# A change to a kernel

A Trainium2 kernel in raw Bass. Each change is traced through the code before it is run; then its result is given, and at the end why.

## The inputs

From the reference program:

~~~python
D_MODEL = 1024
BATCH = 1
SEQ = 256
DEPTH = 1
DEC_BATCH = 8
DEC_SEQ = 16
PAST_LEN = 128
CHUNK = 64
ATT_HEADS = 16
ATT_HEAD_DIM = 64
ATT_KV_HEADS = 4
ATT_WIDTH = ATT_HEADS * ATT_HEAD_DIM
KV_WIDTH = ATT_KV_HEADS * ATT_HEAD_DIM
IDX_HEADS = 4
IDX_DIM = 64
TOPK_MAX = 256
Q_BLOCK = 128
ROPE_THETA = 500000.0
ROPE_FRACTION = 4
SSM_D_INNER = 2 * D_MODEL
SSM_HEAD_DIM = 64
SSM_HEADS = SSM_D_INNER // SSM_HEAD_DIM
SSM_GROUPS = 4
SSM_D_STATE = 128
CONV_WIDTH = 4
CONV_DIM = SSM_D_INNER + 2 * SSM_GROUPS * SSM_D_STATE
N_BRANCHES = 2
IN_SPLITS = (ATT_WIDTH, KV_WIDTH, KV_WIDTH, IDX_HEADS * IDX_DIM, IDX_DIM, IDX_HEADS,
             SSM_D_INNER, CONV_DIM, SSM_HEADS, N_BRANCHES * D_MODEL)
IN_DIM = sum(IN_SPLITS)
PEER_HEADS = 8
PEER_NKEYS = 128
PEER_EXPERTS = PEER_NKEYS * PEER_NKEYS
PEER_QDIM = 256
PEER_TOPK = 16
PEER_BLOCK = 256
DN_ALPHA = (2.0 * DEPTH) ** 0.25
DN_BETA = (8.0 * DEPTH) ** -0.25
LN_EPS = 1e-5
RMS_EPS = 1e-5
NEG_INF = -1e30
~~~

The reference program's inputs, by name, type and shape:

~~~text
x_prompt: float32 [1, 256, 1024]
x_sample: float32 [8, 16, 1024]
cache_k: float32 [1, 8, 128, 4, 64]
cache_v: float32 [1, 8, 128, 4, 64]
cache_kidx: float32 [1, 8, 128, 64]
state_conv: float32 [1, 8, 3, 3072]
state_ssm: float32 [1, 8, 32, 64, 128]
w_in: float32 [1, 1024, 9060]
b_gate: float32 [1, 2048]
conv_w: float32 [1, 4, 3072]
conv_b: float32 [1, 3072]
dt_bias: float32 [1, 32]
a_log: float32 [1, 32]
d_skip: float32 [1, 32]
ssm_norm_w: float32 [1, 2048]
w_attn_br: float32 [1, 1024, 1024]
w_ssm_br: float32 [1, 2048, 1024]
w_out: float32 [1, 1024, 1024]
ln1_g: float32 [1, 1024]
ln1_b: float32 [1, 1024]
peer_wq: float32 [1, 1024, 2048]
peer_keys1: float32 [1, 128, 128]
peer_keys2: float32 [1, 128, 128]
peer_u: float32 [1, 16384, 1024]
peer_v: float32 [1, 16384, 1024]
ln2_g: float32 [1, 1024]
ln2_b: float32 [1, 1024]
~~~

## The kernel

This version passes the check below. Parts that the changes do not touch are left out, as marked.

~~~python
from contextlib import ExitStack, contextmanager
import numpy as np
import concourse.bass as bass
from concourse import mybir
from concourse.alu_op_type import AluOpType as ALU
ACT = mybir.ActivationFunctionType
F32 = mybir.dt.float32
U32 = mybir.dt.uint32
AX_X = mybir.AxisListType.X
ds = bass.ds
P = 128
D = 1024
KC = D // P
TILES = 3
TOK = TILES * P
SEQ, DEC_B, DEC_S, PAST = 256, 8, 16, 128
HEADS, HD, KVH, REP = 16, 64, 4, 4
# ... lines 18 to 20 left out
DI, SH, G, N = 2048, 32, 4, 128
CONV, CW = 3072, 4
CC = CONV // P
PH, NK, PTOP = 8, 128, 16
# ... lines 25 to 28 left out
LOG_SCALE = HD ** -0.5
# ... lines 30 to 33 left out
O_GATE = O_DT + SH
SEG = DEC_S + CW - 1
ROWS = DEC_B * (CW - 1) + CW + 1
VR, SR = 4, 2
WB = 2
RING = 3
SLOTS = RING * WB
# ... lines 41 to 53 stand in the diff
    t = np.arange(P)
    parts = {}
    parts["ident"] = np.eye(P)
    stream = t // DEC_S
# ... lines 58 to 77 left out
    half = rd // 2
    inv = np.float32(500000.0) ** (-(np.arange(half, dtype=np.float32) * np.float32(2)) / np.float32(rd))
    pos = np.stack([t, P + t, PAST + t % DEC_S], 1).astype(np.float32)
# ... lines 81 to 85 left out
    at, cols = 0, []
# ... lines 87 to 93 left out
class Steps:
    def __init__(self, tick, limit, places):
        self.tick, self.limit, self.places, self.n, self.seen = tick, limit, places, 0, []
    def run(self, times):
        for _ in range(times):
# ... lines 99 to 101 left out
    def at(self, place):
        share = self.places(place)
        self.run(share[self.seen.count(place) % len(share)])
        self.seen.append(place)
# ... lines 106 to 109 left out
class Count:
    def __init__(self, sem, start=0, step=1):
        self.sem, self.n, self.step = sem, start, step
# ... lines 113 to 116 left out
    def take(self, eng):
        self.n += 1
        eng.wait_ge(self.sem, self.n * self.step)
    def upto(self, eng):
        eng.wait_ge(self.sem, self.n * self.step)
class Own:
    def __init__(self, eng, sem):
        self.eng, self.step = eng, Count(sem)
        self.last = self.step
    def __call__(self, ins, signal=None):
        self.last = self.step if signal is None else signal
# ... lines 128 to 132 left out
        self.n, self.t, self.streams, self.first = n, TILE[n], TILE[n] == 2, n == 0
# ... lines 134 to 136 left out
def build(nc, a, out, where):
    ctx = ExitStack()
    with ctx:
# ... lines 140 to 144 left out
        def const(name):
            at, shape = where[name]
# ... lines 147 to 150 left out
        ident, tri, same, adm, nadm, id64 = (const(k) for k in ("ident", "tri", "same", "adm", "nadm", "id64"))
        blk, par, parcol, pair, cos, sin, iota = (const(k) for k in ("blk", "par", "parcol", "pair", "cos", "sin", "iota"))
# ... lines 153 to 155 left out
        headp = sb("headp", 3 * SH)
# ... lines 157 to 161 left out
        BIG = sb("BIG", LAY + CARRY + PEER + KEPT)
        big = [0]
        def take(words):
            v = BIG[:, big[0]:big[0] + words]
            big[0] += words
            return v
        xT = take(KC * P).rearrange("p (k t) -> p k t", k=KC)
        C, YD, B, Z, GX, W = take(CC * P), take(3584), take(2048), take(2048), take(2048), take(4864)
# ... lines 170 to 177 left out
        gate = take(TILES * P)
# ... lines 179 to 183 left out
        xc = C.rearrange("p (c t) -> p c t", c=CC)
        yTv = C[:, 0:2048].rearrange("p (k t) -> p k t", k=16)
        sc, cand = C[:, 0:2048], C[:, 2048:3072]
        ya, attnT, xbt = YD[:, 0:D], YD[:, D:2 * D].rearrange("p (k t) -> p k t", k=KC), YD[:, D:D + 2560]
        tails, qp = YD[:, 0:3072], YD[:, 0:2048]
        qkv = y = B
        x2, ln2 = B[:, D:2 * D], B.rearrange("p (a n) -> p a n", a=2)
        qT = Z.rearrange("p (c t) -> p c t", c=16)
        x1 = GX[:, 0:D]
# ... lines 193 to 199 stand in the diff
            big[0] = zone
            if q.streams:
                q.xraw2 = take(CC * q.raw)
                big[0] = zone
                q.kT = take(5 * P).rearrange("p (v t) -> p v t", v=5)
                q.own = slice(0, P)
                q.kcT = take(5 * 512).rearrange("p (v j s) -> p v j s", v=5, j=4)
            else:
                q.xraw2 = take(CC * q.raw)
                big[0] = zone
                q.kT, q.own = carried_k, slice(q.t * P, q.t * P + P)
            q.xraw = q.xraw2.rearrange("p (c t) -> p c t", c=CC)
            q.qn = take(512).rearrange("p (r t) -> p r t", r=REP)
# ... lines 213 to 219 stand in the diff
            q.PT = take(1024).rearrange("p (h r t) -> p h r t", h=2, r=REP)
            if q.streams:
                q.qm = take(512).rearrange("p (r t) -> p r t", r=REP)
                q.tail = take(CC * q.nrow).rearrange("p (c j) -> p c j", c=CC)
                far = [take(D) for _ in range(2)]
# ... lines 225 to 227 left out
                q.rtmp = [take(160) for _ in range(4)]
            else:
                assert big[0] <= LAY
                q.rtmp = [W[:, 3200 + 160 * i:3360 + 160 * i] for i in range(4)]
            big[0] = zone
            q.xdt = [take(512) for _ in range(2)]
            q.xdtd = [take(512) for _ in range(2)]
# ... lines 235 to 260 left out
        ts16 = tiny(128).rearrange("p (h k) -> p h k", h=PH)
        pos, phi = tiny(128, U32), tiny(128, U32)
        phf, e1, e2 = tiny(128), tiny(128), tiny(128)
        room[0] = [small[:, :], 0]
        s8 = tiny(8)
        dtr, dtv, dta, dtu, dtw, av = (tiny(SH) for _ in range(6))
        acs, ex = tiny(2 * SH), tiny(3 * SH)
        negA = tiny(SH)
# ... lines 269 to 279 left out
        sb_filled, sb_drained = sem("s_bank_filled"), sem("s_bank_drained")
        dve_step = sem("dve_step")
        fill_done, fill_kept = sem("sample_fill_done"), sem("sample_fill_kept")
        conv_done, silu_done, tails_ready = sem("conv_done"), sem("silu_done"), sem("tails_ready")
        rope_done, cache_in = sem("rope_done"), sem("cache_in")
# ... lines 285 to 287 left out
        dt_e, dt_v = sem("dt_steps_by_act"), sem("dt_steps_by_dve")
        a_ready, sum_ready, ex_ready = sem("a_ready"), sem("sums_ready"), sem("decays_ready")
        gates_ready = sem("gates_ready")
# ... lines 291 to 299 left out
        keys_in, score_e, score_v = sem("keys_in"), sem("ts_shifted"), sem("ts_exp")
        idx_ready = sem("idx_ready")
# ... lines 302 to 306 left out
        before, nv, ns = {}, 0, 0
        for q in passes:
# ... lines 309 to 311 left out
            for name, v, w in [("x", 0, 2), ("conv", 0, CONVS), ("rows", 3 * q.first, 0), ("dt", 0, 1), ("qkv", 0, 4),
# ... lines 313 to 317 left out
                nv, ns = nv + v, ns + w
# ... lines 319 to 322 left out
        def _(sp):
            def load_x(q, dst, done):
                src = a["x_sample"].rearrange("b s n -> (b s) n") if q.streams else a["x_prompt"][0][q.t * P:(q.t + 1) * P]
                sp.dma_start(dst, src).then_inc(done, 16)
# ... lines 327 to 331 left out
            def load(source, released):
                for h in range(2):
                    b = count[0] % 4
                    count[0] += 1
                    if free[b] is not None:
                        sp.wait_ge(*free[b])
                    sp.dma_start(wbuf[b], source[:, HALF * h:HALF * h + HALF, :]).then_inc(w_in_sem[b], 16)
# ... lines 339 to 345 left out
            def old_state(c):
                sp.dma_start(passes[0].sst[c % STATES], old[c]).then_inc(old_in[c % STATES], 16)
            def store_new_rows(q):
                t = q.t
                if t != 0:
                    sp.wait_ge(sb_drained, SR + before[q.n, "attention"][1])
                    dst = out["s_conv"][0].rearrange("b j n -> (b j) n") if t == 2 else out["p_conv"][0, 0]
                    sp.dma_start(dst, tails[0:q.nrow, :]).then_inc(tails_out[q.n], 16)
                sp.wait_ge(rope_done, q.n + 1)
                for name, o, n in (("k", O_K, 256), ("v", O_V, 256), ("kidx", O_KI, 64)):
# ... lines 356 to 361 left out
                    sp.dma_start(dst, qkv[:, o:o + n]).then_inc(kv_out[q.n], 16)
            sp.dma_start(ident, a["table"][:, 0:P]).then_inc(const_in, 16)
            load_x(passes[0], x1, x_in[0])
            for q in passes:
                n = q.n
                at = {name: before[n, name] for name in ("conv", "qkv", "z", "ya", "ym", "out", "wq")}
                for i in range(CONVS):
                    load(wtile(w_in, O_XBC + 512 * i), (sb_filled, at["conv"][1] + i + 1))
                    if q.first and i == 1:
                        sp.dma_start(rowsin[0:24, :], a["state_conv"][0].rearrange("b j n -> (b j) n")).then_inc(rows_in, 16)
                        sp.dma_start(rowsin[24:28, :], a["conv_w"][0]).then_inc(rows_in, 16)
                        sp.dma_start(rowsin[28:29, :], a["conv_b"]).then_inc(rows_in, 16)
                        sp.dma_start(normin[0:16, :], a["ssm_norm_w"][0].rearrange("(c p) -> c p", p=P)).then_inc(rows_in, 16)
                    if q.first and i == 4:
                        sp.dma_start(cst[:, P:], a["table"][:, P:]).then_inc(const_in, 16)
# ... lines 377 to 387 stand in the diff
                    sp.dma_start(q.keys2[:, 1, :], a["peer_keys2"][0]).then_inc(keys_in, 16)
                for j in range(8):
                    if q.first and j == 2:
# ... lines 391 to 393 left out
                    load(wtile(w_in, O_Z + 512 * j if j < 4 else O_GATE + 512 * (j - 4)),
                         (fill_done, j + 1) if q.first else (sb_filled, at["z"][1] + j + 1))
                for b in range(2):
                    load(wtile(a["w_attn_br"][0], 512 * b), (vb_filled, at["ya"][0] + b + 1))
                if not q.first:
                    store_new_rows(q)
                for i in range(2):
# ... lines 401 to 405 left out
                    if q.first:
                        sp.wait_ge(vb_filled, before[n, "ssd"][0])
                        for c in range(SOON, STATES):
                            old_state(c)
                        for c in range(16):
                            sp.wait_ge(new_ready, 2 * (c + 1))
                            sp.dma_start(new[c], q.sst[c % STATES]).then_inc(new_out[c % STATES], 16)
                            if 1 <= c and c - 1 + STATES < 16:
                                k = (c - 1) % STATES
                                sp.wait_ge(new_out[k], 16 * ((c - 1) // STATES + 1))
                                old_state(c - 1 + STATES)
                        for k in range(STATES):
                            sp.wait_ge(new_out[k], 16 * (16 // STATES))
                    if q.t == 1:
                        sp.wait_ge(sb_drained, SR + before[n, "yT"][1])
                        sp.dma_start(out["p_ssm"][0, 0].rearrange("(c h) q n -> (h q) c n", h=2),
                                     pso.rearrange("p (c n) -> p c n", c=16)).then_inc(pso_out, 16)
                    sp.wait_ge(y_done, n + 1)
                    for k, name in enumerate(("ln1_g", "ln1_b")):
                        sp.dma_start(ln1[:, k, :], a[name][0].partition_broadcast(P)).then_inc(ln1_in[n], 16)
                    sp.wait_ge(sb_filled, before[n, "ym"][1])
# ... lines 427 to 429 left out
                if n + 1 < TILES:
                    sp.wait_ge(mixed_ready, 2 * (n + 1))
# ... lines 432 to 434 left out
            sp.wait_ge(h_ready, TILES)
            for i, name in enumerate(("ln2_g", "ln2_b")):
                sp.dma_start(ln2[:, i, :], a[name][0].partition_broadcast(P)).then_inc(ln2_in, 16)
            for n, t in enumerate(TILE):
                dst = out["y_sample"].rearrange("b s n -> (b s) n") if t == 2 else out["y_prompt"][0][t * P:(t + 1) * P]
                sp.wait_ge(y_out_ready, n + 1)
                sp.dma_start(dst, yout[n]).then_inc(y_out, 16)
            sp.wait_ge(pso_out, 16)
            for q in passes:
                sp.wait_ge(kv_out[q.n], 16 * 3)
                if q.t:
                    sp.wait_ge(tails_out[q.n], 16)
            sp.wait_ge(y_out, 16 * TILES)
        @block.gpsimd
        def _(pool):
            for i, name in enumerate(("dt_bias", "a_log", "d_skip")):
                pool.dma_start(headp[:, i * SH:(i + 1) * SH], a[name][0].partition_broadcast(P)).then_inc(par_in, 16)
            pool.dma_start(wdt, a["w_in"][0][:, O_DT:O_DT + SH].rearrange("(k p) n -> p k n", p=P)).then_inc(wdt_in, 16)
            table_u, table_v = a["peer_u"][0], a["peer_v"][0]
            def gather(table, slot, col, done):
# ... lines 455 to 462 stand in the diff
                        k = b % RING * WB + j
                        gather(table_u, uslot[k], WB * b + j, u_in[k])
                c = b - 2
# ... lines 466 to 472 left out
        def _(pe):
            vf, vd = Count(vb_filled), Count(vb_drained)
            sf, sd = Count(sb_filled), Count(sb_drained)
            loaded = [Count(s, step=16) for s in w_in_sem]
            tile_at = [0]
            mm = nc.tensor.matmul
# ... lines 479 to 495 left out
            def tick(k):
# ... lines 497 to 499 left out
                if b % BLOCKS == 0:
                    if b == 0:
                        pe.wait_ge(fill_kept, FILLS)
                    else:
                        pe.wait_ge(acc_read, b // BLOCKS)
# ... lines 505 to 510 left out
            steps = Steps(tick, 0, tick_places)
# ... lines 512 to 548 left out
            def turn(dst, src, ids):
                return nc.tensor.transpose(dst, src, ids)
# ... lines 551 to 574 left out
            def mixer(q):
# ... lines 576 to 616 left out
                if t != 0:
                    if q.streams:
                        pe.wait_ge(tails_ready, 1)
                    for c in range(6):
                        dst = sbank()
                        for i in range(4):
                            src = q.tail[:, 4 * c + i, :] if q.streams else q.xraw[:, 4 * c + i, P:P + 3]
                            last = turn(dst[0:q.nrow, i * P:(i + 1) * P], src, ident)
# ... lines 625 to 628 left out
                dst = sbank()
                for v in range(KVH):
                    last = mm(dst[0:64, v * P:(v + 1) * P], qkv[:, O_K + v * HD:O_K + (v + 1) * HD], ident, start=True, stop=True)
                sf.give(last)
# ... lines 633 to 643 stand in the diff
                def turn_q(o):
                    dst = vbank()
                    for r in range(REP):
                        for half in range(2 if q.streams else 1):
                            last = mm(dst[64 * half:64 * half + 64, r * P:(r + 1) * P],
                                      qkv[:, o + r * HD:o + (r + 1) * HD], ident, start=True, stop=True)
                    vf.give(last)
                def dot_keys(v):
                    for pr in range(2):
                        dst = vbank()
                        for r in (2 * pr, 2 * pr + 1):
                            o = (r % 2) * 256
                            if t < 2:
                                last = mm(dst[:, o:o + q.keys], q.qn[0:64, r, :], q.kT[0:64, v, 0:q.keys], start=True, stop=True)
# ... lines 658 to 721 left out
                pe.wait_ge(silu_done, q.n + 1)
# ... lines 723 to 738 left out
                def decays(g):
                    dst = vbank()
                    vf.give(mm(dst[:, 0:P], xc[:, 16 + g, :], xc[:, 20 + g, :], start=True, stop=True))
                    for half in range(2):
                        dst = vbank()
                        for i in range(4):
                            hh = g * 8 + half * 4 + i
# ... lines 746 to 830 left out
                def scores(quarters, ring, bank):
# ... lines 832 to 835 left out
                    for quarter in quarters:
                        dst = bank()
                        for i in range(4):
                            last = mm(dst[:, i * P:(i + 1) * P], qT[:, 4 * quarter + i, :], keysT[:, i % 2, :],
                                      start=True, stop=True)
                        ring.give(last)
                phase("wq")
                for j in range(2):
                    product(xT, sf, sbank)
# ... lines 845 to 863 stand in the diff
            steps.limit = TICKS
            for _ in range(LATE):
                steps.at("last")
            places.append(steps.seen)
            steps.run(TICKS)
        @block.scalar
        def _(act):
            sf, sd = Count(sb_filled), Count(sb_drained, start=SR)
# ... lines 872 to 876 left out
            def f(o, i, func=ACT.Copy, **kw):
                return nc.scalar.activation(o, i, func, **kw)
# ... lines 879 to 882 left out
            def tick(k):
                if 1 <= k <= TOTAL:
# ... lines 885 to 887 left out
                    for j in range(WB):
                        last = f(diag[:, (k - 1) % DIAGS * WB + j, :], id64, scale=w8[(k - 1) % 2][:, j:j + 1])
# ... lines 890 to 895 left out
            steps = Steps(tick, 0, tick_places)
            def kept(j):
                return (Z if j < 4 else GX)[:, j % 4 * 512:j % 4 * 512 + 512]
            def fill(k):
                k -= 1
                if 0 <= k < FILLS:
# ... lines 902 to 910 stand in the diff
                sd.give(f(xT[:, 4 * half:4 * half + 4, :], src[:, :].rearrange("p (k s) -> p k s", k=4)))
            def conv_tile(q, i):
                src, c = bank(), slice(4 * i, 4 * i + 4)
                if q.streams:
                    for k in range(4):
                        last = f(q.xraw[:, 4 * i + k, :].rearrange("p (b s) -> p b s", b=DEC_B)[:, :, 3:SEG],
                                 src[:, k * P:(k + 1) * P].rearrange("p (b s) -> p b s", b=DEC_B))
                    sd.give(last)
                else:
                    sd.give(f(q.xraw[:, c, 3:3 + P], src[:, :].rearrange("p (c t) -> p c t", c=4)))
            def mixer(q):
                t = q.t
                step = fills.at if q.first else steps.at
                if q.first:
                    for half in range(2):
                        keep_T(half)
                    for i in range(EARLY):
# ... lines 928 to 933 stand in the diff
                for j in range(4):
# ... lines 935 to 959 stand in the diff
                    for c in range(6):
                        src = bank()
                        sd.give(f(tails[0:q.nrow, c * 512:(c + 1) * 512], src[0:q.nrow, :]))
                step("tails")
                src = bank()
                sd.give(f(q.kT[0:64, 0:4, q.own], src[0:64, :].rearrange("p (v s) -> p v s", v=4)))
                src = bank()
                sd.give(f(q.kT[0:64, 4, q.own], src[0:64, 0:P]))
                if q.streams:
                    for v in range(5):
                        src = bank()
                        sd.give(f(q.kcT[:, v, :, :], src[:, :].rearrange("p (j s) -> p j s", j=4)))
                step("keys")
                def exps(v):
                    n = q.n * KVH + v
# ... lines 975 to 1014 left out
                f(ex[:, 2 * SH:3 * SH], ex[:, 2 * SH:3 * SH], ACT.Exp).then_inc(ex_ready, 1)
# ... lines 1016 to 1023 left out
                for g in range(G):
                    act.wait_ge(seg_ready, q.n * G + g + 1)
                    f(q.MT[g % 2], q.MT[g % 2], ACT.Exp).then_inc(seg_exp, 1)
# ... lines 1027 to 1039 left out
                f(rstd[:, 0:G], ms[:, 0:G], ACT.Sqrt, scale=1.0 / 512, bias=eps).then_inc(rms_root, 1)
# ... lines 1041 to 1057 left out
                step("hT")
                if q.first:
                    src = bank()
                    sd.give(f(keysT, src[:, 0:256].rearrange("p (a n) -> p a n", a=2)))
                def keep_qT(quarters):
                    for quarter in quarters:
                        src = bank()
                        sd.give(f(qT[:, 4 * quarter:4 * quarter + 4, :], src[:, :].rearrange("p (c s) -> p c s", c=4)))
                def keep_qp(j):
                    src = bank()
                    sd.give(f(qp[:, j * 512:(j + 1) * 512], src[:, :]))
                act.wait_ge(h_ready, q.n + 1)
                for j in range(2):
                    keep_qp(j)
# ... lines 1072 to 1086 stand in the diff
                for i in range(3):
# ... lines 1088 to 1102 stand in the diff
            root(2, 1, var2_ready, root2_ready)
        @block.vector
        def _(dve):
            own = Own(dve, dve_step)
# ... lines 1107 to 1114 left out
            def bc(ap, shape):
                return ap.to_broadcast([P] + list(shape))
# ... lines 1117 to 1144 left out
            def tick(k):
# ... lines 1146 to 1148 left out
                if 1 <= k <= TOTAL:
                    dve.wait_ge(gelu_done, k)
                    at = (k - 1) * WB
                    tt(w8[(k - 1) % 2], gl[(k - 1) % 2], gate[:, at:at + WB], ALU.mult).then_inc(w_ready, 1)
# ... lines 1153 to 1160 left out
            steps = Steps(tick, 0, tick_places)
# ... lines 1162 to 1168 left out
            def mixer(q):
                t = q.t
                step = fills.at if q.first else steps.at
                if q.first:
# ... lines 1173 to 1175 left out
                    src = bank()
                    own(cp(normT[:, :], src[:, 0:16]), vd)
                    own.settle()
                    own(cp(q.xraw.rearrange("p c (b s) -> p c b s", b=DEC_B)[:, :, :, 0:3],
# ... lines 1180 to 1186 stand in the diff
                        own(cp(q.xraw[:, :, 0:3], carried_raw))
                own.settle()
                arrived = Count(sb_drained, start=SR + before[q.n, "conv"][1])
                for c in range(CC):
                    if c % 4 == 0:
                        arrived.take(dve)
                    if q.streams:
                        row = q.xraw[:, c, :].rearrange("p (b s) -> p b s", b=DEC_B)
                        fir([row[:, :, k:k + DEC_S] for k in range(CW)], xc[:, c, :].rearrange("p (b s) -> p b s", b=DEC_B),
                            rowsT[:, c, :]).then_inc(conv_done, 1)
                    else:
                        row = q.xraw[:, c, :]
                        fir([row[:, k:k + P] for k in range(CW)], xc[:, c, :], rowsT[:, c, :]).then_inc(conv_done, 1)
                        if c % 6 == 5:
                            step("z")
                if q.streams:
                    cp(q.tail.rearrange("p c (b j) -> p c b j", b=DEC_B),
                       q.xraw.rearrange("p c (b s) -> p c b s", b=DEC_B)[:, :, :, DEC_S:SEG]).then_inc(tails_ready, 1)
# ... lines 1205 to 1209 left out
                def rope(o, heads):
                    v = qkv[:, o:o + heads * HD].rearrange("p (h n) -> p h n", h=heads)
                    T = [x[:, 0:heads * 8].rearrange("p (h n) -> p h n", h=heads) for x in q.rtmp]
                    c, s = bc(cos[:, t, :].unsqueeze(1), [heads, 8]), bc(sin[:, t, :].unsqueeze(1), [heads, 8])
# ... lines 1214 to 1218 left out
                    own(tt(v[:, :, 0:8], T[0], T[1], ALU.subtract))
                    own(tt(v[:, :, 8:16], T[2], T[3], ALU.add))
                    own.settle()
                rope(0, HEADS + KVH)
                rope(O_QI, IH + 1)
                dve.sem_inc(rope_done, 1)
                if t == 0:
                    own(cp(carried_v, qkv[:, O_V:O_V + 256]))
                if q.first:
# ... lines 1228 to 1236 stand in the diff
                own(tsc(dta, dtr, -1.0, None, ALU.mult))
                own.settle()
                tt(dta, dta, dtr, ALU.max).then_inc(dt_v, 1)
                dve.wait_ge(dt_e, 2 * q.n + 1)
                tsc(dtw, dtu, 1.0, None, ALU.add).then_inc(dt_v, 1)
                own(tsc(dtv, dtu, 1.0, -1.0, ALU.add, ALU.add))
                dve.wait_ge(dt_e, 2 * q.n + 2)
                own.settle()
                own(tsc(dta, dtv, 0.0, None, ALU.is_equal))
                own.settle()
                own(tt(dtv, dtv, dta, ALU.add))
                own(tt(dtw, dtw, dta, ALU.add))
# ... lines 1249 to 1251 left out
                own(tt(dtw, dtw, dtu, ALU.mult))
                own.settle()
                own(tt(dtv, dtv, dtw, ALU.mult))
                own.settle()
                own(stt(dtv, dtr, 0.0, dtv, ALU.max, ALU.add))
                if q.first:
# ... lines 1258 to 1263 stand in the diff
                    src = bank()
                    v = src[:, :].rearrange("p (r s) -> p r s", r=REP)
                    if t < 2:
                        vd.give(cp(q.qn[0:64, :, :], v[0:64]))
                    else:
                        cp(q.qn[0:64, :, :], v[0:64])
                        vd.give(tt(q.qm, v, bc(pair.unsqueeze(1), [REP, P]), ALU.mult))
                S = q.keys
                def index_scores():
                    s, tmp = q.score[:, 0:S], q.scoret[:, 0:S]
                    for pr in range(2):
                        src = bank()
                        for r in range(2):
                            hh = 2 * pr + r
                            wi = qkv[:, O_WI + hh:O_WI + hh + 1]
# ... lines 1279 to 1306 left out
                def logits(v):
# ... lines 1308 to 1311 left out
                    for pr in range(2):
                        src = bank()
                        own(tt(lm[:, 2 * pr:2 * pr + 2, 0:S], src[:, :].rearrange("p (r s) -> p r s", r=2)[:, :, 0:S],
                               bc(q.negm[:, 0:S].unsqueeze(1), [2, S]), ALU.add), vd)
# ... lines 1316 to 1320 left out
                def normalise(v):
                    n = q.n * KVH + v
                    o = 4 * (n % 2)
                    dve.wait_ge(exp_done, n + 1)
                    own(nc.vector.reciprocal(rec[:, o:o + 4], sums[:, o:o + 4]))
                    own.settle()
# ... lines 1327 to 1333 stand in the diff
                        index_scores()
                        select()
                    else:
# ... lines 1337 to 1340 left out
                    step("item2")
                    if v < KVH:
                        normalise(v)
                    step("item3")
                dve.wait_ge(gates_ready, q.n + 1)
# ... lines 1346 to 1353 left out
                tt(ex[:, 2 * SH:3 * SH], acs[:, SH:2 * SH], acs[:, 0:SH], ALU.subtract).then_inc(sum_ready, 1)
# ... lines 1355 to 1359 left out
                def decays(g):
                    k, hs = g % 2, slice(g * 8, g * 8 + 8)
# ... lines 1362 to 1365 left out
                    for half in range(2):
                        src = bank()
                        for i in range(4):
                            hh = g * 8 + half * 4 + i
# ... lines 1370 to 1380 left out
                for g in range(G):
# ... lines 1382 to 1384 left out
                    tt(MT, MT, bc(cbm.unsqueeze(1), [8, P]), ALU.mult).then_inc(mt_ready, 1)
# ... lines 1386 to 1401 left out
                    hs = slice(g * 8, g * 8 + 8)
# ... lines 1403 to 1436 left out
                tt(y4, y4, bc(rstd[:, 0:G].unsqueeze(2), [G, 512]), ALU.mult).then_inc(yn_ready, 1)
                step("yT")
                for i in range(2):
# ... lines 1440 to 1444 left out
                    tt(ya[:, c], ya[:, c], g1, ALU.add).then_inc(mixed_ready, 1)
                    step("ym")
                step("mixedT")
                dve.wait_ge(x2_in[q.n], 16)
                dve.wait_ge(ln1_in[q.n], 32)
                for b in range(2):
                    src = bank()
                    c = slice(b * 512, (b + 1) * 512)
# ... lines 1453 to 1456 left out
                step("hT")
                for _ in range(2):
                    step("wq")
                for quarter in range(2):
# ... lines 1461 to 1467 stand in the diff
                        own(nc.vector.max(val[:, at], s))
                    own.settle()
                    for s, val, idx in rows:
                        own(nc.vector.max_index(idx[:, at], val[:, at], s))
                    own.settle()
                    if at.start == 0:
# ... lines 1474 to 1527 stand in the diff
            fills = Steps(lambda k: None, 0, fill_places)
            for q in passes:
                steps.limit = q.n * BLOCKS
# ... lines 1531 to 1537 stand in the diff
            last_norm(2)
        assert places[0] == places[1] == places[2], "ticks out of step"
_INS = ['x_prompt', 'x_sample', 'cache_k', 'cache_v', 'cache_kidx', 'state_conv', 'state_ssm', 'w_in', 'b_gate', 'conv_w',
        'conv_b', 'dt_bias', 'a_log', 'd_skip', 'ssm_norm_w', 'w_attn_br', 'w_ssm_br', 'w_out', 'ln1_g', 'ln1_b',
        'peer_wq', 'peer_keys1', 'peer_keys2', 'peer_u', 'peer_v', 'ln2_g', 'ln2_b']
_OUTS = [("y_prompt", (1, SEQ, D)), ("y_sample", (DEC_B, DEC_S, D)), ("p_k", (1, 1, SEQ, KVH, HD)), ("p_v", (1, 1, SEQ, KVH, HD)),
         ("p_kidx", (1, 1, SEQ, HD)), ("p_conv", (1, 1, CW - 1, CONV)), ("p_ssm", (1, 1, SH, HD, N)),
         ("s_k", (1, DEC_B, DEC_S, KVH, HD)), ("s_v", (1, DEC_B, DEC_S, KVH, HD)), ("s_kidx", (1, DEC_B, DEC_S, HD)),
         ("s_conv", (1, DEC_B, CW - 1, CONV)), ("s_ssm", (1, DEC_B, SH, HD, N))]
# ... lines 1547 to 1562 left out
~~~

## The check

Each version is built for the chip and then run in the instruction-level simulator with its race detector on. The run must end, and the outputs must be finite and agree with the reference within bounds. A version can fail by a data race, a semaphore race, a deadlock, NaN or inf, wrong values, a read of memory that it has not written, or a refusal by the build. The simulator fills memory that was never written with NaN and refuses most reads of bytes that still belong to an earlier tile.

## Change 1, to the kernel above

~~~diff
--- before.py
+++ after.py
@@ -41,13 +41,15 @@
 BLOCKS = PH * PTOP // WB
 TOTAL = TILES * BLOCKS
 TICKS = TOTAL + 2
+PARTS = 4
+PART = BLOCKS // PARTS
 DIAGS = 4
 EARLY, CONVS, HALF = 2, CC // 4, KC // 2
 LATE = 8
 STATES, SOON = 8, 6
 FILLS = 8
 FILL_AT = dict(dt=(2,), keys=(1,), item1=(1,), item2=(1, 0))
-TICKS_AT = dict(dt=(0,), z=(2,), gates=(2,), item2=(0,), item3=(0,), ya=(2,), y=(0,), yT=(2,), ym=(2,), mixedT=(2,), out=(2,), hT=(2,), wq=(2,), last=(2,))
+TICKS_AT = dict(dt=(0,), z=(1, 0), gates=(1, 0), xbt=(2,), y=(2, 1), late=(2, 1), last=(2,))
 LN2_AT = {2 * BLOCKS + 12: 0, 2 * BLOCKS + 24: 1}
 TILE = (2, 0, 1)
 def const_table():
@@ -193,7 +195,7 @@
         yout = [GX[:, 0:D], GX[:, D:2 * D], Z[:, 0:D]]
         pso = W[:, 0:2048]
         ln1 = W[:, 2560:4608].rearrange("p (a n) -> p a n", a=2)
-        hot = W[:, 3200:4224].rearrange("p (k j) -> p k j", j=PTOP)
+        hot = W[:, 3200:3712].rearrange("p (k j) -> p k j", j=PTOP)
         rowsin, normin = YD[:, 0:3072], YD[:, 3072:3072 + P]
         def lay(q):
             zone = LAY if q.streams else LAY - 4864
@@ -213,7 +215,8 @@
             q.score, q.negm, q.scoret = take(256), take(256), take(256)
             if q.streams:
                 big[0] = zone + 4672
-                q.kc = take(5 * 512).rearrange("p (v n) -> p v n", v=5)
+                q.kc = take(2048).rearrange("p (b n) -> p b n", b=DEC_B)
+                q.kic = take(512).rearrange("p (b n) -> p b n", b=DEC_B)
                 q.vc = take(2048).rearrange("p (b n) -> p b n", b=DEC_B)
             spot = big[0]
             q.lm = [take(1024).rearrange("p (r s) -> p r s", r=REP) for _ in range(2)]
@@ -377,11 +380,8 @@
                 for j in range(4):
                     load(wtile(w_in, 512 * j), (sb_filled, at["qkv"][1] + j + 1))
                 if q.first:
-                    for v in range(KVH):
-                        sp.dma_start(q.kc[:, v, :].rearrange("p (b n) -> p b n", b=DEC_B),
-                                     a["cache_k"][0][:, :, v, :].rearrange("b s n -> s b n")).then_inc(cache_in, 16)
-                    sp.dma_start(q.kc[:, 4, :].rearrange("p (b n) -> p b n", b=DEC_B),
-                                 a["cache_kidx"][0].rearrange("b s n -> s b n")).then_inc(cache_in, 16)
+                    sp.dma_start(q.kc, a["cache_k"][0].rearrange("b s v n -> s b (v n)")).then_inc(cache_in, 16)
+                    sp.dma_start(q.kic, a["cache_kidx"][0].rearrange("b s n -> s b n")).then_inc(cache_in, 16)
                     sp.dma_start(q.vc, a["cache_v"][0].rearrange("b s v n -> s b (v n)")).then_inc(cache_in, 16)
                     sp.dma_start(bgrow[0:4, :], a["b_gate"][0].rearrange("(r n) -> r n", n=512)).then_inc(bg_in, 16)
                     sp.dma_start(q.keys2[:, 0, :], a["peer_keys1"][0]).then_inc(keys_in, 16)
@@ -455,8 +455,8 @@
                 pool.indirect_dma_start(slot, None, table, bass.IndirectOffsetOnAxis(ap=eidx[:, col:col + 1], axis=0)).then_inc(done, 16)
             for b in range(TICKS):
                 if b < TOTAL:
-                    if b % (BLOCKS // 2) == 0:
-                        pool.wait_ge(idx_ready, b // (BLOCKS // 2) + 1)
+                    if b % PART == 0:
+                        pool.wait_ge(idx_ready, b // PART + 1)
                     for j in range(WB):
                         if b >= RING:
                             pool.wait_ge(dot_done, WB * (b - RING) + j + 1)
@@ -633,11 +633,13 @@
                 dst = sbank()
                 sf.give(mm(dst[0:64, 0:P], qkv[:, O_KI:O_KI + HD], ident, start=True, stop=True))
                 if q.streams:
-                    pe.wait_ge(cache_in, 16 * 6)
+                    pe.wait_ge(cache_in, 16 * 3)
                     for v in range(5):
                         dst = sbank()
                         for j in range(4):
-                            last = turn(dst[:, j * P:(j + 1) * P], q.kc[:, v, j * P:(j + 1) * P], ident)
+                            for half in range(2):
+                                src = q.kic[:, 2 * j + half, :] if v == KVH else q.kc[:, 2 * j + half, v * HD:(v + 1) * HD]
+                                last = mm(dst[64 * half:64 * half + 64, j * P:(j + 1) * P], src, ident, start=True, stop=True)
                         sf.give(last)
                 s_written()
                 step("keys")
@@ -845,19 +847,20 @@
                     step("wq")
                 scores((0, 1), vf, vbank)
                 for j in range(2):
-                    step("late")
+                    steps.at("late")
                     product(xT, sf, sbank)
-                step("late")
+                steps.at("late")
                 scores((2, 3), sf, sbank)
                 phase("end")
-                step("late")
-                step("late")
+                steps.at("late")
+                steps.limit = q.n * BLOCKS + PART
+                steps.at("late")
                 if q.n + 1 < TILES:
                     x_to_T(passes[q.n + 1])
                 for i in range(3):
                     if q.n + 1 < TILES and i < EARLY:
                         conv_tile(i)
-                    step("late")
+                    steps.at("late")
             for q in passes:
                 steps.limit = q.n * BLOCKS
                 mixer(q)
@@ -902,9 +905,9 @@
                     act.wait_ge(fill_done, k + 1)
                     f(kept(k), psum[6 + k % 2][:, :]).then_inc(fill_kept, 1)
             fills = Steps(fill, FILLS + 1, fill_places)
-            def exp_scores(n, half):
-                act.wait_ge(score_e, 2 * n + half + 1)
-                v = ts16[:, 4 * half:4 * half + 4, :]
+            def exp_scores(n, part):
+                act.wait_ge(score_e, PARTS * n + part + 1)
+                v = ts16[:, 2 * part:2 * part + 2, :]
                 f(v, v, ACT.Exp).then_inc(score_v, 1)
             def keep_T(half):
                 src = bank()
@@ -928,6 +931,8 @@
                         conv_tile(q, i)
                 for i in range(EARLY, CONVS):
                     conv_tile(q, i)
+                    if i == CONVS - 1 and not q.first:
+                        exp_scores(q.n - 1, 2)
                     step("conv")
                 src = bank()
                 sd.give(f(dtr, src[:, 0:SH]))
@@ -935,25 +940,30 @@
                     src = bank()
                     sd.give(f(qkv[:, j * 512:(j + 1) * 512], src[:, :]))
                     if j == 3 and not q.first:
-                        exp_scores(q.n - 1, 1)
+                        exp_scores(q.n - 1, 3)
                     step("qkv")
-                if not q.first:
+                def time_steps():
+                    act.wait_ge(dt_v, 2 * q.n + 1)
+                    if q.first:
+                        f(negA, headp[:, SH:2 * SH], ACT.Exp)
+                    f(dtu, dta, ACT.Exp, scale=-1.0).then_inc(dt_e, 1)
+                    act.wait_ge(dt_v, 2 * q.n + 2)
+                    f(dtw, dtw, ACT.Ln).then_inc(dt_e, 1)
+                    act.wait_ge(conv_done, CC * (q.n + 1))
+                    f(C, C, ACT.Silu).then_inc(silu_done, 1)
+                def glu():
+                    f(Z, Z, ACT.Silu)
+                    f(GX, GX, ACT.Sigmoid).then_inc(gates_ready, 1)
+                if q.first:
+                    time_steps()
+                else:
                     for j in range(8):
                         src = bank()
                         sd.give(f(kept(j), src[:, :]))
+                        if j == 5:
+                            time_steps()
                         step("z" if j < 4 else "gates")
-                act.wait_ge(dt_v, 2 * q.n + 1)
-                if q.first:
-                    f(negA, headp[:, SH:2 * SH], ACT.Exp)
-                f(dtu, dta, ACT.Exp, scale=-1.0).then_inc(dt_e, 1)
-                act.wait_ge(dt_v, 2 * q.n + 2)
-                f(dtw, dtw, ACT.Ln).then_inc(dt_e, 1)
-                def glu():
-                    f(Z, Z, ACT.Silu)
-                    f(GX, GX, ACT.Sigmoid).then_inc(gates_ready, 1)
-                act.wait_ge(conv_done, CC * (q.n + 1))
-                f(C, C, ACT.Silu).then_inc(silu_done, 1)
-                if not q.first:
+                    sd.upto(act)
                     glu()
                 step("dt")
                 if t != 0:
@@ -1072,15 +1082,17 @@
                     step("wq")
                 keep_qT((0, 1))
                 for j in range(2, 4):
-                    step("late")
+                    steps.at("late")
                     keep_qp(j)
-                step("late")
+                steps.at("late")
                 keep_qT((2, 3))
                 for quarter in (2, 3):
                     src = bank()
                     sd.give(f(sc[:, quarter * 512:(quarter + 1) * 512], src[:, :]))
-                step("late")
-                step("late")
+                exp_scores(q.n, 0)
+                steps.at("late")
+                steps.limit = q.n * BLOCKS + PART
+                steps.at("late")
                 if q.n + 1 < TILES:
                     for half in range(2):
                         keep_T(half)
@@ -1088,15 +1100,15 @@
                     if q.n + 1 < TILES and i < EARLY:
                         conv_tile(passes[q.n + 1], i)
                     if i == 2:
-                        exp_scores(q.n, 0)
-                    step("late")
+                        exp_scores(q.n, 1)
+                    steps.at("late")
             for q in passes:
                 steps.limit = q.n * BLOCKS
                 mixer(q)
             steps.limit = TICKS
             for i in range(LATE):
-                if i == LATE - 1:
-                    exp_scores(2, 1)
+                if i in (LATE // 2 - 1, LATE - 1):
+                    exp_scores(2, 2 + i // (LATE // 2))
                 steps.at("last")
             places.append(list(steps.seen))
             steps.run(TICKS)
@@ -1180,7 +1192,8 @@
                            rowsT[:, :, 0:24].rearrange("p c (b j) -> p c b j", b=DEC_B)))
                 else:
                     dve.wait_ge(sb_drained, SR + before[q.n - 1, "end"][1])
-                    pick(q.n - 1, 1, lambda place: step("conv" if place < CONVS - EARLY else "qkv"))
+                    pick(q.n - 1, 2, lambda: step("conv"))
+                    pick(q.n - 1, 3, lambda: step("qkv"))
                     if t == 0:
                         own(nc.vector.memset(q.xraw[:, :, 0:3], 0.0))
                     else:
@@ -1228,9 +1241,7 @@
                     for _ in range(4):
                         step("qkv")
                 else:
-                    for _ in range(4):
-                        step("gates")
-                step("dt")
+                    step("gates")
                 dve.wait_ge(par_in, 48)
                 own(tt(dtr, dtr, headp[:, 0:SH], ALU.add))
                 own.settle()
@@ -1258,6 +1269,10 @@
                     own(tsc(negA, negA, -1.0, None, ALU.mult))
                 own.settle()
                 tt(av, dtv, negA, ALU.mult).then_inc(a_ready, 1)
+                if not q.first:
+                    for _ in range(3):
+                        step("gates")
+                step("dt")
                 step("tails")
                 step("keys")
                 def keep_q():
@@ -1327,7 +1342,7 @@
                     lm = q.lm[n % 2]
                     tt(lm[:, :, 0:S], lm[:, :, 0:S], bc(rec[:, o:o + 4].unsqueeze(2), [REP, S]), ALU.mult).then_inc(probs_ready, 1)
                 if q.streams:
-                    dve.wait_ge(cache_in, 16 * 6)
+                    dve.wait_ge(cache_in, 16 * 3)
                 keep_q()
                 for m, v in enumerate(items):
                     if v == KVH:
@@ -1461,7 +1476,9 @@
                     src = bank()
                     own(cp(sc[:, quarter * 512:(quarter + 1) * 512], src[:, :]), vd)
                 own.settle()
-                pick(q.n, 0, lambda place: step("late"))
+                pick(q.n, 0, lambda: steps.at("late"))
+                steps.limit = q.n * BLOCKS + PART
+                pick(q.n, 1, lambda: steps.at("late"))
             def best_of_two(rows):
                 for at in (slice(0, 8), slice(8, 16)):
                     for s, val, idx in rows:
@@ -1474,54 +1491,51 @@
                         for s, val, idx in rows:
                             own(nc.vector.match_replace(s, val[:, at], s, GONE))
                         own.settle()
-            def pick(n, half, pause):
-                chunks, heads = range(8 * half, 8 * half + 8), range(4 * half, 4 * half + 4)
-                hs, ns = slice(4 * half, 4 * half + 4), slice(64 * half, 64 * half + 64)
+            def pick(n, part, pause):
+                chunks, heads = range(4 * part, 4 * part + 4), range(2 * part, 2 * part + 2)
+                hs, ns = slice(2 * part, 2 * part + 2), slice(32 * part, 32 * part + 32)
                 for c in chunks[::2]:
                     best_of_two([(sc[:, x * NK:(x + 1) * NK], v16[:, x, :], i16[:, x, :]) for x in (c, c + 1)])
-                    pause(c % 8 // 2)
+                    pause()
                 own(cp(f16[:, chunks[0]:chunks[-1] + 1, :], i16[:, chunks[0]:chunks[-1] + 1, :]))
                 v4 = v16.rearrange("p (h a) k -> p h a k", a=2)
                 for hh in heads:
-                    own(tt(cand[:, hh % 4 * 256:(hh % 4 + 1) * 256].rearrange("p (i j) -> p i j", i=PTOP),
+                    own(tt(cand[:, hh % 2 * 256:(hh % 2 + 1) * 256].rearrange("p (i j) -> p i j", i=PTOP),
                            bc(v4[:, hh, 0, :].unsqueeze(2), [PTOP, PTOP]), bc(v4[:, hh, 1, :].unsqueeze(1), [PTOP, PTOP]),
                            ALU.add))
                 own.settle()
-                for hh in heads[::2]:
-                    best_of_two([(cand[:, x % 4 * 256:(x % 4 + 1) * 256], ts16[:, x, :], pos[:, x * PTOP:(x + 1) * PTOP])
-                                 for x in (hh, hh + 1)])
-                    pause(4 + hh % 4 // 2)
+                best_of_two([(cand[:, x % 2 * 256:(x % 2 + 1) * 256], ts16[:, x, :], pos[:, x * PTOP:(x + 1) * PTOP])
+                             for x in heads])
+                pause()
                 f4 = f16.rearrange("p (h a) k -> p h a k", a=2)
                 for a_half, (op, by, e) in enumerate(((ALU.logical_shift_right, 4, e1), (ALU.bitwise_and, 15, e2))):
                     own(tsc(phi[:, ns], pos[:, ns], by, None, op))
                     own.settle()
                     own(cp(phf[:, ns], phi[:, ns]))
                     own.settle()
-                    own(tt(hot, bc(phf[:, ns].unsqueeze(2), [64, PTOP]), bc(iota.unsqueeze(1), [64, PTOP]), ALU.is_equal))
+                    own(tt(hot, bc(phf[:, ns].unsqueeze(2), [32, PTOP]), bc(iota.unsqueeze(1), [32, PTOP]), ALU.is_equal))
                     own.settle()
                     for hh in heads:
-                        hv = hot[:, hh % 4 * PTOP:(hh % 4 + 1) * PTOP, :]
+                        hv = hot[:, hh % 2 * PTOP:(hh % 2 + 1) * PTOP, :]
                         own(tt(hv, hv, bc(f4[:, hh, a_half, :].unsqueeze(1), [PTOP, PTOP]), ALU.mult))
                     own.settle()
                     own(nc.vector.tensor_reduce(e[:, ns], hot, AX_X, ALU.add))
                     own.settle()
-                    if a_half == 0:
-                        pause(6)
-                at = slice(n * P + 64 * half, n * P + 64 * half + 64)
+                at = slice(n * P + 32 * part, n * P + 32 * part + 32)
                 own(stt(eidx[:, at], e1[:, ns], float(NK), e2[:, ns], ALU.mult, ALU.add))
                 own(cp(s8[:, hs], ts16[:, hs, 0]))
                 own.settle()
                 dve.sem_inc(idx_ready, 1)
-                own(tt(ts16[:, hs, :], ts16[:, hs, :], bc(s8[:, hs].unsqueeze(2), [4, PTOP]), ALU.subtract))
+                own(tt(ts16[:, hs, :], ts16[:, hs, :], bc(s8[:, hs].unsqueeze(2), [2, PTOP]), ALU.subtract))
                 own.settle()
                 dve.sem_inc(score_e, 1)
-                pause(7)
-                dve.wait_ge(score_v, 2 * n + half + 1)
+                pause()
+                dve.wait_ge(score_v, PARTS * n + part + 1)
                 own(nc.vector.tensor_reduce(s8[:, hs], ts16[:, hs, :], AX_X, ALU.add))
                 own.settle()
                 own(nc.vector.reciprocal(s8[:, hs], s8[:, hs]))
                 own.settle()
-                own(tt(gate[:, at].rearrange("p (h k) -> p h k", h=4), ts16[:, hs, :], bc(s8[:, hs].unsqueeze(2), [4, PTOP]),
+                own(tt(gate[:, at].rearrange("p (h k) -> p h k", h=2), ts16[:, hs, :], bc(s8[:, hs].unsqueeze(2), [2, PTOP]),
                        ALU.mult))
                 own.settle()
             own(nc.vector.memset(zero, 0.0))
@@ -1531,7 +1545,8 @@
                 mixer(q)
             steps.limit = TICKS
             dve.wait_ge(sb_drained, SR + before[2, "end"][1])
-            pick(2, 1, lambda place: steps.at("last"))
+            for part in (2, 3):
+                pick(2, part, lambda: steps.at("last"))
             places.append(list(steps.seen))
             steps.run(TICKS)
             add_experts(2)
~~~

### Trace

1. Hunks in order.
 - Constants: PARTS=4, PART=64//4=16; new TICKS_AT.
 - `hot`: 1024 to 512 words.
 - `q.kc`: five 512-word planes become `kc` [8,256] plus `kic` [8,64].
 - SP: six cache DMAs become three on `cache_in`.
 - Pool: `idx_ready` per 16 blocks.
 - PE: cache transposes become half-height matmuls; wait 48; "late" now goes through `steps.at` with a raised limit.
 - ACT: `exp_scores` in quarters; `time_steps` moved into j==5; `sd.upto`; late places.
 - DVE: `pick` in quarters, the gates/dt places moved, cache wait 48, two picks at the end.

2. Space and cache. `take(2048)+take(512)` is 2560 words, equal to the old 5*512, so `q.vc` and all later offsets stay. SP writes `q.kc` from `"b s v n -> s b (v n)"`: [128,8,256], the shape `vc` has. `kic` gets [128,8,64]. Completions: 3 × 16 = 48, and both PE and DVE wait `16 * 3`. That is the full total, so it cannot be met partly.

3. PE cache matmuls. v=0, j=0, half=0: lhsT = `kc[:, 0, 0:64]` (K=128, M=64), rhs ident, output partitions 0:64, columns 0:128. half=1: batch 1, partitions 64:128. v=3, j=3, half=1: batch 7, columns 192:256. v=4 takes `kic[:, 7, :]`. The old transpose put batch 2j+half, feature n on partition 64*half+n, and so does this. Could `start=True` harm earlier parts of the bank? The Trainium skill's PSUM page says first_mm clears bits, not data, and nothing here accumulates. Output start partitions 0 and 64 are column-tile starts. Values agree.

4. Places must match across engines. Late on PE: 2 in the j loop, 1, 1, limit raised, 1, then 3: eight. ACT: 2, 1, then `exp_scores(q.n, 0)`, 1, limit raised, 1, 3: eight, the raise after the fourth. DVE: `pick` pauses twice in the chunk loop (4 chunks, step 2), once after the candidates, once after `score_e`: four; raise; four more. All equal. Conv: PE and ACT places for i=2..5 are four against pick part 2's four; qkv four against part 3's four. DVE gates: 1+3=4 against ACT j=4..7. dt now follows gates on DVE as on ACT. PE's conv, qkv and gates places are unprinted but unchanged.

5. Exponential handshake. Part 0: DVE increments `score_e` to 1 after its third pause; ACT reaches the wait for 1 after three lates. Part 1: ACT waits for 2 at i==2, after lates 5, 6, 7; DVE gives it after those same three. Part 2 of pass 0: ACT waits for 3 at i==5, after conv places 1 to 3. Part 3: j==3, after three qkv places. Last: i=3 gives part 2+0, i=7 gives 2+1, the waits being 4*2+3=11 and 12. Every one meets its increment, with no cycle.

6. Can a tick need an index or a gate that is not there yet? BLOCKS=64. Pass 0: limit 0 through late 4, then 16. Lates 5 to 8 have counts 4..7, shares 2,1,2,1: six ticks, 0..5. Tick k uses gate of block k-1, at most block 4, inside part 0 (blocks 0..15), written before the limit rises. Pass 1 starts at 6; even at two per place the conv and qkv places leave it below block 32. Pass 1 ends at no more than 64+6=70, pass 2 begins part 2 at block 96. Pass 2 ends at no more than 134; eight "last" places add 16, giving 150, below 160. Pool: `b % 16 == 0` waits b//16+1; at b=176 that is 12, and 3×4 increments exist.

7. Ticks inside pass 0: what might they overwrite? The streams pass is laid from LAY, over later regions, so expert slots may lie on its buffers. By the late phase the state stores are finished: SP waits all `new_out[k]` before loading `ln1`, and DVE waits `ln1_in` before h and thus before `idx_ready`. Attention and scan results were consumed before h. The early gathers already ran ahead in the old version for a few slots. The accumulating banks: tick b=0 has `pe.wait_ge(fill_kept, FILLS)`, and fills use psum[6] and [7]; this closes that sharing. The exact slot addresses are in left-out lines, so a remainder of doubt stays.

8. `last_norm` at tick 140 writes GX, where x1 and the kept gates live. Could it now fire in pass 2's late? The maximum there is 134 by step 6, so it fires in "last", as before. The `add_experts` call for an earlier pass lies in unprinted code; `acc_read` still pairs with tick b%64==0 on PE. Its trigger is not visible.

9. `pick` indexing. part=3: chunks 12..15, heads 6,7, ns 96:128, columns n*128+96 to +128. `sc` columns 1536:2048. `cand` uses hh%2 to reach 0:512. `hot` is 32×16=512, and `hv` covers rows 0:16 and 16:32. The reduce gives 32 values into `e[:, 96:128]`. gate slice 32 words as h=2,k=16. Parts 0 and 1 read quarters 0 and 1, both copied by DVE and settled; parts 2 and 3 read ACT's copies after `dve.wait_ge(sb_drained, SR + before[...,"end"][1])`. Reuse of `cand` and `hot` between parts follows settles.

10. Moved dt work. ACT at j==5 has passed z×4 and gates 1; DVE passes z×4 and gates 1, then produces `dt_v` 2n+1. ACT gives `dt_e`, DVE gives `dt_v` 2n+2, ACT applies Ln. Then `conv_done` 24*(n+1): all firs precede gates on DVE. DVE reads nothing of C between there and `silu_done`. Meanwhile PE may fill two small banks and stall, but DVE needs nothing from PE until gates 2, which comes after. No cycle. PE's tick 1 at gates is met by both.

11. ACT same-engine read after write: `kept(6)`, `kept(7)` are now written just before `glu()` reads Z and GX. `sd.upto(act)` waits for the full count of ACT's own drains, so GX is complete. In the first pass `glu` is not called here, as before; its conversion order is untouched. C written by DVE is covered by `conv_done`.

12. Weighing. No fault was found in counts, indices, operands or order. The riskiest new access is the expert traffic in pass 0's late phase, over banks 6 and 7 and the slots; the bank side closes at `pe.wait_ge(fill_kept, FILLS)` and the gate side at `steps.limit = q.n * BLOCKS + PART` placed after part 0. The doubt left is a race in unprinted layout or scratch. The forecast is a pass.

Verdict before the run: it passes the check (chance of passing: 80 in 100).

### Result

The version passed the check. It also gave the right result on a Trainium2 chip.

## Why change 1 passed

A near version failed with a data race:

~~~text
RaceCondition: Single-core race (core 0)
READ(BIG) without proper synchronization with prior op WRITE(BIG) which is Activation instruction #239, but this READ is only synchronized with Activation instructions through #237.
Prior Instruction I-9427 : ACT Activation wait:S[s_bank_filled]>=115 out=[dt.float32@BIG_set+12800:[[39880, 128], [1, 512]]] in=[dt.float32@bank4_set:[[512, 128], [1, 512]], 0, 1, 0] func=ActivationFunctionType.Copy  update:S[s_bank_drained]++1
Current Instruction I-9437 : ACT Activation out=[dt.float32@BIG_set+11776:[[39880, 128], [1, 2048]]] in=[dt.float32@BIG_set+11776:[[39880, 128], [1, 2048]], 0, 1, 0] func=ActivationFunctionType.Sigmoid  update:S[gates_ready]++1
~~~

From that version to this one:

~~~diff
--- before.py
+++ after.py
@@ -964,4 +964,5 @@
                             time_steps()
                         step("z" if j < 4 else "gates")
+                    sd.upto(act)
                     glu()
                 step("dt")
~~~

The easiest place to break was the Scalar engine's read of `GX`. `GX` starts at word 1024+3072+3584+2048+2048 = 11776 of `BIG`. The near version's message has a Sigmoid reading 2048 words from 11776, unordered with a Copy that writes 512 words at 12800. That Copy is `kept(6)`: 11776+2·512.

The old code ran the dt exchange after all eight copies. The `dt_e` increment, the Vector engine's reply and `act.wait_ge(dt_v, 2 * q.n + 2)` likely ordered them before `glu()`. The change moves that exchange into `if j == 5`, so copies 6 and 7 come after it. The waits that follow in the near version are those of `bank()` and of the ticks, whose bodies are wholly or partly left out, and its message says the read is synchronised only through #237 while the Copy is #239.

`sd.upto(act)` is the only line that differs. It waits on `s_bank_drained`, the semaphore the Copy increments, up to the running count. The body of `give`, which advances that count, is left out.

This near version on a chip: not run.

The trace in hindsight. The forecast was right. Step 11 decided it: it took the copies just before `glu()` as a read after write and closed it with `sd.upto(act)`. It did not say that the old dt exchange had been the guard. Step 12 ranked expert traffic as the riskiest access, while the near version broke at step 11's. Steps 4, 7, 8 and 10 rested in part on left-out lines: the PE places, the slot addresses, the `add_experts` trigger, and the Tensor engine's bank stall. The pass settles step 7's doubt about layout for the tested build. The tick counts recount: 6 after pass 0, at most 70, 134 and 150.

To carry over. When a cross-engine exchange is moved earlier in an engine's stream, check which later same-engine reads it had ordered behind that engine's writes, and find the completion wait that now covers the writes left after it.
